# A change to a kernel

A Trainium2 kernel in raw Bass. Each change is traced through the code before it is run; then its result is given, and at the end why.

## The inputs

From the reference program:

~~~python
D_MODEL = 1024
BATCH = 1
SEQ = 256
DEPTH = 2
DEC_BATCH = 1
DEC_SEQ = 1024
PAST_LEN = 256
GRID_W = 64
N_HEADS = 16
HEAD_DIM = D_MODEL // N_HEADS
WIN_H = 8
WIN_W = 16
Q_BW = WIN_W
KEY_BW = 2 * WIN_W
CTX_QBLOCK = 128
D_FF = ((8 * D_MODEL // 3 + 255) // 256) * 256
N_BANDS = 16
PE_DIM = 1 + 2 * N_BANDS
FILT_W = 64
MOD_SHIFT = 0.05
DECAY_MIN = math.log(1e2) / 1.5
DECAY_MAX = math.log(1e2) / 0.3
N_HY = (DEPTH + 1) // 2
N_NA = DEPTH // 2
ALPHA = (2 * DEPTH) ** 0.25
BETA = (8 * DEPTH) ** -0.25
LN_EPS = 1e-5
kernel_name = "hyena_natten_deepnorm_dit_step"
_drawn_inputs = setup_inputs
def setup_inputs(seed: int = 0) -> dict:
    key = jax.random.key(seed)
    ks = iter(jax.random.split(key, 40))
    f32 = jnp.float32
    def nrm(shape, scale):
        return jax.random.normal(next(ks), shape, f32) * scale
    D = D_MODEL
    return {
        "x_prompt": nrm((BATCH, SEQ, D), 1.0),
        "x_sample": nrm((DEC_BATCH, DEC_SEQ, D), 1.0),
        "cache_k": nrm((DEC_BATCH, N_NA, N_HEADS, PAST_LEN, HEAD_DIM), 1.0),
        "cache_v": nrm((DEC_BATCH, N_NA, N_HEADS, PAST_LEN, HEAD_DIM), 1.0),
        "c": nrm((DEC_BATCH, D), 1.0),
        "c_ctx": nrm((D,), 1.0),
        "ada_w": nrm((DEPTH, D, 6 * D), 0.5 * D ** -0.5),
        "ada_b": nrm((DEPTH, 6 * D), 0.02),
        "ln1_g": 1.0 + nrm((DEPTH, D), 0.02),
        "ln1_b": nrm((DEPTH, D), 0.02),
        "ln2_g": 1.0 + nrm((DEPTH, D), 0.02),
        "ln2_b": nrm((DEPTH, D), 0.02),
        "ffn_w_in": nrm((DEPTH, D, 2 * D_FF), D ** -0.5),
        "ffn_w_out": nrm((DEPTH, D_FF, D), BETA * D_FF ** -0.5),
        "hy_w_in": nrm((N_HY, D, 3 * D), D ** -0.5),
        "hy_sconv_w": nrm((N_HY, 3, 3 * D), 3 ** -0.5),
        "hy_sconv_b": nrm((N_HY, 3 * D), 0.02),
        "hy_pe_w1": nrm((N_HY, PE_DIM, FILT_W), PE_DIM ** -0.5),
        "hy_pe_b1": nrm((N_HY, FILT_W), 0.02),
        "hy_pe_w2": nrm((N_HY, FILT_W, FILT_W), FILT_W ** -0.5),
        "hy_pe_b2": nrm((N_HY, FILT_W), 0.02),
        "hy_pe_w3": nrm((N_HY, FILT_W, 2 * D), FILT_W ** -0.5),
        "hy_sin_freq": 1.0 + nrm((N_HY, 2, FILT_W), 0.1),
        "hy_decay": jax.random.uniform(next(ks), (N_HY, 2 * D), f32, DECAY_MIN, DECAY_MAX),
        "hy_bias": nrm((N_HY, D), 1.0),
        "hy_w_out": nrm((N_HY, D, D), BETA * D ** -0.5),
        "na_w_qkv": nrm((N_NA, D, 3 * D), D ** -0.5),
        "na_rpb": nrm((N_NA, N_HEADS, 2 * WIN_H - 1, 2 * WIN_W - 1), 0.1),
        "na_w_out": nrm((N_NA, D, D), BETA * D ** -0.5),
    }
def setup_inputs(seed=0):
    import zlib
    import numpy as np
    out = dict(_drawn_inputs(seed))
    spreads = {}
    factors = {'cache_k': 8.0, 'cache_v': 7.547, 'na_rpb': 64.0}
    for name, (base, spread) in spreads.items():
        noise = np.random.default_rng([zlib.crc32(name.encode()), seed]).standard_normal(out[name].shape)
        drawn = base * np.exp(spread * noise) if base else spread * noise
        out[name] = __import__('jax').numpy.asarray(drawn.astype(out[name].dtype))
    for name, factor in factors.items():
        out[name] = (out[name] * factor).astype(out[name].dtype)
    return out
~~~

## The kernel

This version passes the check below. Parts that the changes do not touch are left out, as marked.

~~~python
import concourse.bass as bass
from concourse import mybir
from collections import namedtuple
from contextlib import ExitStack
import math
import numpy as np
F32 = mybir.dt.float32
F32R = mybir.dt.float32r
BF16 = mybir.dt.bfloat16
ALU = mybir.AluOpType
ACT = mybir.ActivationFunctionType
AX = mybir.AxisListType
# ... lines 13 to 29 left out
RPB_H, RPB_W = 23, 63
# ... lines 31 to 34 left out
E_FILT, E_IN, E_FWD, E_INV, E_OUT, E_FFN, E_QKV = 10, 24, 9, 24, 8, 6 * FC, 24
def hyena_natten_step(nc, t):
    ctx = ExitStack()
    with ctx:
        names = [0]
        def sb(name, shape, dt=F32, where=ctx):
            names[0] += 1
            return where.enter_context(nc.sbuf_tensor(f"{name}_{names[0]}", shape, dt))
        def sem(name, where=ctx):
            names[0] += 1
            if where is ctx:
                return ctx.enter_context(nc.semaphore(f"{name}_{names[0]}"))
            handle = nc.alloc_semaphore(f"{name}_{names[0]}")
            stage_sems.append(handle)
            return handle
# ... lines 50 to 88 left out
        w_loaded = [sem("w_loaded0"), sem("w_loaded1")]
        w_hi, w_split, w_used = sem("w_hi"), sem("w_split"), sem("w_used")
        def at(c, i=None, n=0):
            return c if i is None or n == 0 else i * n + c
        def load_entry(sp, c, src, i=None, n=0, width=1024):
            if c >= 2:
                sp.wait_ge(w_split, at(c - 1, i, n))
            sp.dma_start(raw[:, c % 2, 0:width], src).then_inc(w_loaded[c % 2], 16)
        def split_hi(act, c, i=None, n=0, width=1024):
            s = c % 2
            act.wait_ge(w_loaded[s], at(16 * (c // 2) + 16, i, 8 * n))
            if c >= 2:
                act.wait_ge(w_used, at(c - 1, i, n))
            act.activation(wh[:, s, 0:width], raw[:, s, 0:width], ACT.Copy).then_inc(w_hi, 1)
        def split_lo(pool, c, i=None, n=0, width=1024):
            s = c % 2
            pool.wait_ge(w_hi, at(c + 1, i, n))
            pool.tensor_tensor(wl[:, s, 0:width], raw[:, s, 0:width], wh[:, s, 0:width].bitcast(F32),
                               ALU.subtract).then_inc(w_split, 1)
# ... lines 108 to 119 left out
        def modulation(dve, done, layer, sc, sh, ln):
            m0 = layer * 48
            scale, shift = mod[:, m0 + sc * 8:m0 + sc * 8 + 8, :], mod[:, m0 + sh * 8:m0 + sh * 8 + 8, :]
            dve.tensor_scalar(aff[:, 0, :, :], scale, 1.0, None, ALU.add).then_inc(done, 1)
# ... lines 124 to 126 left out
            else:
                g = ln_p[:, ln, :].unsqueeze(2).to_broadcast([128, 8, 2])
                b = ln_p[:, ln + 1, :].unsqueeze(2).to_broadcast([128, 8, 2])
                dve.tensor_tensor(aff[:, 1, :, :], aff[:, 0, :, :], b, ALU.mult).then_inc(done, 1)
                dve.wait_ge(done, 2)
                dve.tensor_tensor(aff[:, 1, :, :], aff[:, 1, :, :], shift, ALU.add).then_inc(done, 1)
                dve.tensor_tensor(aff[:, 0, :, :], aff[:, 0, :, :], g, ALU.mult).then_inc(done, 1)
                dve.tensor_scalar(axs[:, :, :], ln_p[:, ln:ln + 2, :], ALPHA, None, ALU.mult).then_inc(done, 1)
            dve.wait_ge(done, 5)
        e0 = 0
        t_h, t_l = [x[:, :, :].rearrange("p k t -> p (k t)").rearrange("p (n d) -> p n d", n=10) for x in (a_h, a_l)]
        with stage() as st:
            ei = E_FILT
            base = (nc.sbuf_base + 31) // 32 * 32
            sb("arena_f", [128, 25600], F32, st)
            def place(name, at_byte, shape, dt=F32):
                return nc.alloc_sbuf_tensor_at(f"{name}_f", shape, dt, offset=at_byte).ap()
# ... lines 144 to 173 left out
            pt = st.enter_context(nc.psum_tensor("ps_tr", [128, 512], F32))
            pa = st.enter_context(nc.psum_tensor("ps_ad", [128, 512], F32))
            m_in, c_in, hdb_ok, mlp_mm, arg_ok, dve_s, hd_ok = [
                sem(n, st) for n in ("m_in", "c_in", "hdb_ok", "mlp_mm", "arg_ok", "dve_s", "hd_ok")]
            f_w = [sem(f"f_w{b}", st) for b in range(2)]
            g_out = [sem(f"g_out{b}", st) for b in range(4)]
            ag_in = [sem(f"ag_in{b}", st) for b in range(8)]
            x_in = [sem(f"x_in{k}", st) for k in range(KT)]
            dec_ok, pe_k, win_ok, ker_ok, pq_ok, ph_ok, pl_ok, dft, odd_ok, spec_ev, pe_c, mod_ok = [
                sem(n, st) for n in ("dec_ok", "pe_k", "win_ok", "ker_ok", "pq_ok", "ph_ok", "pl_ok", "dft", "odd_ok", "spec_ev",
                                 "pe_c", "mod_ok")]
            coef, xh_ok, xm_ok, xl_p, xl_v = [sem(n, st) for n in ("coef", "xh_ok", "xm_ok", "xl_p", "xl_v")]
            z_ok, conv, cst, s_ok, fold, tr, th_ok, tl_ok, s_out, x0_out, a_in, cb_in, cb_ok, ad_ok = [
                sem(n, st) for n in ("z_ok", "conv", "cst", "s_ok", "fold", "tr", "th_ok", "tl_ok", "s_out", "x0_out",
# ... lines 188 to 194 stand in the diff
            def gbank(g):
                return pg[1][:, g % 2 * 512:g % 2 * 512 + 512]
            def basis_part(j, hl):
                return bas[j // 5][:, j % 5, hl, :]
            def made_in(s):
# ... lines 200 to 211 left out
            def _(sp):
                for dst, src in ((feats[:, :], t["feats"]), (w1[:, :], t["pe_w1"]), (w2[:, :], t["pe_w2"]),
                                 (fcol[:, :], t["fcol"])):
                    sp.dma_start(dst, src).then_inc(m_in, 16)
                for dst, src in ((cvec[:, :, :], t["cvec"]), (negt[:, :], t["negt"]), (par[:, :], t["par"]),
                                 (ident[:, :], t["ident"])):
                    sp.dma_start(dst, src).then_inc(c_in, 16)
# ... lines 219 to 236 left out
                for s in range(40):
# ... lines 238 to 253 left out
                    if s == 20:
                        load_entry(sp, ei, wsrc(ei))
                        load_entry(sp, ei + 1, wsrc(ei + 1))
                for b in range(4):
                    sp.wait_ge(g_out[b], 320)
                sp.sem_inc(x0_out, 1)
                def load_ada(n):
                    if n >= 2:
                        sp.wait_ge(ad_ok, 2 * n - 2)
                    sp.dma_start(awr[n % 2], t["ada_t"][n, :, :].rearrange("p (a k) -> p a k", k=128)).then_inc(a_in[n % 2], 16)
                sp.wait_ge(dft, 40)
                sp.dma_start(cb[:, :, :], t["crow"]).then_inc(cb_in, 16)
                load_ada(0)
                load_ada(1)
                for i in range(4):
                    for cc in range(2):
# ... lines 270 to 285 stand in the diff
            @block.gpsimd
            def _(pool):
                pool.memset(meanw[:, :], 1.0 / D)
                pool.memset(eps[:, :], EPS)
# ... lines 290 to 315 left out
                split_lo(pool, ei)
                split_lo(pool, ei + 1)
                for k in range(0, KT, 2):
                    x_low(k)
                for i in range(4):
                    for j in range(6):
                        split_lo(pool, ei + 2 + j, i, 6)
            @block.scalar
            def _(act):
                def basis_hi(j):
# ... lines 326 to 329 left out
                    act.activation(basis_part(j, 0)[:, 0:w], raw[:, j % 2, 0:w], ACT.Copy).then_inc(w_hi, 1)
# ... lines 331 to 339 left out
                def pq_high(g):
# ... lines 341 to 345 left out
                    act.activation(pq_h[g // 10 % 2][:, g % 10, :, :], pq[:, g % 2, :, :], ACT.Copy).then_inc(ph_ok, 1)
                def odd_half(s):
# ... lines 348 to 350 left out
                    act.activation(odd[:, s % 2, :], bank(s)[:, 256:512], ACT.Copy).then_inc(odd_ok, 1)
# ... lines 352 to 369 left out
                act.activation(hdb[:, 0, :], hd2[:, 0:128], ACT.Copy).then_inc(hd_ok, 1)
                act.activation(hdb[:, 1, :], hd2[:, LS:LS + 128], ACT.Copy).then_inc(hd_ok, 1)
# ... lines 372 to 379 left out
                for s in range(40):
# ... lines 381 to 391 left out
                    if q == 3 and j < 2:
                        split_hi(act, ei + j)
# ... lines 394 to 397 left out
                def high(i, cc, r):
                    b0, b1, src = TR[r]
                    act.wait_ge(tr, 1 + i * 6 + (3 * cc + r + 1))
                    act.activation(t_h[:, b0:b1, slice(i * 256 + 128 * cc, i * 256 + 128 * cc + 128)],
                                   src[:, 0:128 * (b1 - b0)].rearrange("p (b c) -> p b c", c=128),
                                   ACT.Copy).then_inc(th_ok, 1)
                act.wait_ge(cb_in, 16)
                act.activation(cb[:, :, :], cb[:, :, :], ACT.Silu).then_inc(cb_ok, 1)
                for i in range(4):
# ... lines 407 to 415 stand in the diff
                                dst = za
                            elif role == 1:
                                act.wait_ge(x0_out, 1 + i * 32 + 16 * cc)
                                dst = zb
                            else:
                                act.wait_ge(s_out, i * 32 + (16 * cc + 16))
                                act.wait_ge(fold, i * 2 + (cc + 1))
                                dst = zb
# ... lines 424 to 430 stand in the diff
                dve.wait_ge(m_in, 64)
                for layer, (b, q) in enumerate(((0, 2), (1, 3))):
                    dve.wait_ge(mlp_mm, layer + 1)
                    dve.tensor_scalar(arg[:, :], ps_mlp[0:FILT, 0:TOK], fcol[:, b:b + 1],
                                      fcol[:, q:q + 1], ALU.add, ALU.mult).then_inc(dve_s, 1)
                    dve.wait_ge(dve_s, 5 * layer + 1)
                    dve.tensor_scalar(cyc[:, :], arg[:, :], 1.0 / (2 * math.pi), MAGIC, ALU.mult,
                                      ALU.add).then_inc(dve_s, 1)
# ... lines 439 to 441 left out
                    dve.scalar_tensor_tensor(arg[:, :], cyc[:, :], -TWO_PI_HI, arg[:, :], ALU.mult,
                                             ALU.add).then_inc(dve_s, 1)
                    dve.wait_ge(dve_s, 5 * layer + 4)
                    dve.scalar_tensor_tensor(arg[:, :], cyc[:, :], -TWO_PI_LO, arg[:, :], ALU.mult,
                                             ALU.add).then_inc(dve_s, 1)
# ... lines 447 to 451 left out
                dve.sem_inc(spec_ev, 1)
                dve.sem_inc(conv, 1)
                dve.sem_inc(tl_ok, 1)
                def generate(g):
# ... lines 456 to 458 left out
                    dve.scalar_tensor_tensor(ker, ker, 0.05, gbank(g), ALU.add, ALU.mult).then_inc(ker_ok, 1)
# ... lines 460 to 462 left out
                    dve.tensor_tensor(pq[:, g % 2, 0, :], win[:, g % 2, 0, :], win[:, g % 2, 1, :], ALU.add)
                    dve.tensor_tensor(pq[:, g % 2, 1, :], win[:, g % 2, 0, :], win[:, g % 2, 1, :],
                                      ALU.subtract).then_inc(pq_ok, 1)
                def combine(s):
# ... lines 467 to 471 left out
                    dve.tensor_tensor(gout[:, s % 4, 0, :], even, odd[:, s % 2, :], ALU.add)
                    if j % 2 == 0:
                        ins = dve.tensor_tensor(gout[:, s % 4, 1, :], even, odd[:, s % 2, :], ALU.subtract)
                    else:
                        ins = dve.scalar_tensor_tensor(gout[:, s % 4, 1, :], even, -1.0, odd[:, s % 2, :], ALU.mult, ALU.add)
                    ins.then_inc(spec_ev, 1)
                def x_low(k):
                    dve.wait_ge(xh_ok, k + 1)
                    r = xr[k // 4][:, k % 4, 1, :]
                    for p, (p0, p1) in enumerate(PARTS):
                        ins = dve.tensor_scalar(r[:, p0:p1], r[:, p0:p1], aff[:, 0, k, p:p + 1], aff[:, 1, k, p:p + 1],
                                                ALU.mult, ALU.add)
# ... lines 484 to 489 left out
                for s in range(40):
# ... lines 491 to 493 left out
                    if s == 20:
                        dve.wait_ge(pe_c, 16)
                        dve.tensor_tensor(mod[:, 0:16, :], pa[:, 0:32].rearrange("p (a b) -> p a b", b=2),
                                          adab[:, 0:16].unsqueeze(2).to_broadcast([128, 16, 2]), ALU.add).then_inc(mod_ok, 1)
# ... lines 498 to 503 left out
                def low(i, cc, r):
                    b0, b1, src = TR[r]
                    dve.wait_ge(th_ok, i * 6 + (3 * cc + r + 1))
                    cs = slice(i * 256 + 128 * cc, i * 256 + 128 * cc + 128)
                    dve.tensor_tensor(t_l[:, b0:b1, cs], src[:, 0:128 * (b1 - b0)].rearrange("p (b c) -> p b c", c=128),
                                      t_h[:, b0:b1, cs].bitcast(F32), ALU.subtract).then_inc(tl_ok, 1)
                def ada_rows(tiles):
                    for n in tiles:
                        if n == 0:
                            dve.wait_ge(cb_ok, 1)
                        dve.wait_ge(a_in[n % 2], 16 * (n // 2) + 16)
                        for q in range(2):
                            if n or q:
                                dve.wait_ge(ad_ok, 2 * n + q)
                            dve.tensor_tensor_reduce(out=junk, in0=awr[n % 2], in1=cb[:, q, :].rearrange("p (a k) -> p a k", k=128),
                                                     scale=1.0, scalar=0.0, op0=ALU.mult, op1=ALU.add,
                                                     accum_out=acc_a[:, n, q:q + 1]).then_inc(ad_ok, 1)
                for i in range(4):
                    for cc in range(2):
                        for role in range(3):
# ... lines 524 to 529 stand in the diff
                            for n, (p0, p1) in enumerate(PARTS):
                                ins = dve.scalar_tensor_tensor(z[:, p0 + 1:p1], src[:, p0:p1 - 1], w[:, 0, 0:1],
                                                               z[:, p0 + 1:p1], ALU.mult, ALU.add)
                            ins.then_inc(cst, 1)
                            dve.wait_ge(cst, i * 6 + (j + 1))
                            for n, (p0, p1) in enumerate(PARTS):
                                ins = dve.scalar_tensor_tensor(z[:, p0:p1 - 1], src[:, p0 + 1:p1], w[:, 0, 2:3],
                                                               z[:, p0:p1 - 1], ALU.mult, ALU.add)
                            ins.then_inc(conv, 1)
                            if role == 1:
                                dve.wait_ge(conv, 1 + i * 6 + (j + 1))
                                dve.tensor_tensor(zb[:, :], zb[:, :], za[:, :], ALU.mult).then_inc(s_ok, 1)
                                dve.wait_ge(s_ok, i * 2 + (cc + 1))
                                for p0, p1 in PARTS:
                                    h = (p1 - p0) // 2
                                    back = zb[:, p1 - 1:p0 + h - 1:-1]
# ... lines 546 to 558 stand in the diff
                                              adab[:, 16:40].unsqueeze(2).to_broadcast([128, 24, 2]), ALU.add)
            @block.tensor
            def _(pe):
                def early_tile(m):
                    if m == 0:
# ... lines 564 to 566 left out
                    for k in range(8):
                        last = pe.matmul(pa[:, 2 * m:2 * m + 2], w[:, k * 128:k * 128 + 128], silc[:, k, :],
# ... lines 569 to 580 left out
                def transform(s):
# ... lines 582 to 584 left out
                    if s == 30:
                        pe.sem_inc(w_used, 10)
# ... lines 587 to 621 left out
                pe.sem_inc(tr, 1)
                pe.wait_ge(spec_ev, 41)
                pe.wait_ge(mod_ok, 1)
                def transposes(r):
                    b0, b1, dst = TR[r]
                    for b in range(b0, b1):
                        last = pe.transpose(dst[:, (b - b0) * 128:(b - b0) * 128 + 128], za[:, b * 128:b * 128 + 128],
                                            ident[:, :])
                    last.then_inc(tr, 1)
                for i in range(4):
                    for cc in range(2):
# ... lines 633 to 655 stand in the diff
        w0 = e0
        with stage() as st:
            base = (nc.sbuf_base + 31) // 32 * 32
            sb("arena_c", [128, 25600], F32, st)
            def place(name, at_byte, shape, dt=F32):
                return nc.alloc_sbuf_tensor_at(f"{name}_c", shape, dt, offset=base + at_byte).ap()
            ib_h = place("ib_hi", 0, [128, 18, 512], F32R)
# ... lines 663 to 686 stand in the diff
            def _(sp):
                def load_y(n):
                    if n < E_INV:
                        src = y_d[n // 3, n % 3, :, :, :].rearrange("p f n -> p (f n)")
                        load_entry(sp, e0 + n, src[:, 0:entry_width(n)], width=entry_width(n))
# ... lines 692 to 702 stand in the diff
                        sp.wait_ge(y_out[0], 256)
                        load_y(0)
                        load_y(1)
                    for hf in range(2):
                        sp.wait_ge(y_ok, 2 * f + hf + 1)
                        for pm in range(2):
                            if f < 8:
                                dst = y_d[4 * hf:4 * hf + 4, (pm + f) % 2, :, f, :]
                            else:
                                dst = y_d[4 * hf:4 * hf + 4, 2, :, 2 * (f - 8) + pm, :]
                            sp.dma_start(dst.rearrange("c p n -> p c n"),
                                         yb[:, hf, pm, :].rearrange("p (c n) -> p c n", n=128)).then_inc(y_out[hf], 16)
                for hf in range(2):
                    sp.wait_ge(y_out[hf], 320)
                for c in range(8):
                    if c >= 2:
                        sp.wait_ge(al_ok, c - 1)
                    sp.dma_start(sx[:, c % 2, 0:TOK], s_d[c, :, :]).then_inc(sx_in[c % 2], 16)
                    sp.dma_start(sx[:, c % 2, TOK:2 * TOK], x0_d[c, :, :]).then_inc(sx_in[c % 2], 16)
                    for j in range(3):
                        load_y(3 * c + j + 2)
# ... lines 724 to 739 stand in the diff
                        split_lo(pool, e0 + n, width=entry_width(n))
            @block.scalar
            def _(act):
                for f in range(10):
                    for hf in range(2):
# ... lines 745 to 753 stand in the diff
                        split_hi(act, e0)
                split_hi(act, e0 + 1)
                for c in range(8):
                    for j in range(3):
                        n = 3 * c + j + 2
                        split_hi(act, e0 + n, width=entry_width(n))
# ... lines 760 to 766 stand in the diff
                        if j == 2:
                            act.activation(yt[:, LS:TOK], pi[c % 2][:, 1024:1280], ACT.Copy).then_inc(yp_ok, 1)
                    act.wait_ge(g_ok, c + 1)
                    act.activation(a_h[:, c, :], yt[:, :], ACT.Copy).then_inc(ah_ok, 1)
# ... lines 771 to 792 stand in the diff
                    dve.wait_ge(w_hi, e0 + 3 * c + 1)
                    dve.wait_ge(w_split, e0 + 3 * c)
                    dve.tensor_tensor(wl[:, s, :], raw[:, s, :], wh[:, s, :].bitcast(F32), ALU.subtract).then_inc(w_split, 1)
                for c in range(8):
                    sym = pi[c % 2][:, 0:512]
# ... lines 798 to 803 stand in the diff
                    dve.wait_ge(yp_ok, c + 1)
                    dve.wait_ge(sx_in[c % 2], 32 * (c // 2) + 32)
                    dve.scalar_tensor_tensor(yt[:, :], sx[:, c % 2, 0:TOK], hb_p[:, c:c + 1],
                                             yt[:, :], ALU.mult, ALU.add).then_inc(yb2, 1)
                    dve.wait_ge(yb2, c + 1)
                    dve.tensor_tensor(yt[:, :], yt[:, :], sx[:, c % 2, TOK:2 * TOK], ALU.mult).then_inc(g_ok, 1)
# ... lines 810 to 813 left out
            def _(pe):
                for f in range(9):
                    pe.wait_ge(w_split, ef0 + f + 1)
                    if f >= 2:
                        pe.wait_ge(pr_ok, 2 * f - 2)
                    if f < 8:
                        for pm in range(2):
                            first = 4 * ((pm + f) % 2)
                            last = products(pe, ef0 + f, [
# ... lines 823 to 836 stand in the diff
                        pe.wait_ge(w_split, e0 + 3 * c + j + 1)
                        if j == 0 and c < 2:
                            pe.wait_ge(pr_ok, 18 + 2 * c)
                        elif j == 0:
                            pe.wait_ge(al_ok, c - 1)
                        if j < 2:
                            use = [2 * f + (f + j) % 2 for f in range(8)]
                            last = products(pe, e0 + 3 * c + j, [
                                (f, ib_h[:, u, :], ib_l[:, u, :], out[:, 512 * j:512 * j + 512])
                                for f, u in enumerate(use)], ((0, 512),))
                        else:
                            bh = ib_h[:, 16:18, :].rearrange("p a (b n) -> p (a b) n", n=256)
                            bl = ib_l[:, 16:18, :].rearrange("p a (b n) -> p (a b) n", n=256)
                            last = products(pe, e0 + 3 * c + 2, [
                                (b, bh[:, b, :], bl[:, b, :], out[:, 1024:1280]) for b in range(4)], ((0, 256),))
                        last.then_inc(w_used, 1)
# ... lines 853 to 856 left out
        def stage_rest(layer, e0):
# ... lines 858 to 860 left out
            with stage() as st:
                base = nc.sbuf_base
                sb("arena", [128, 25344], F32, st)
                def place(name, at_byte, shape, dt=F32):
                    return nc.alloc_sbuf_tensor_at(f"{name}_l{layer}", shape, dt, offset=base + at_byte).ap()
# ... lines 866 to 884 left out
                x_in = [sem(f"x_in{k}", st) for k in range(KT)]
                xs_ok, coef1, coef2, xa_ok, y_out = [sem(n, st) for n in ("xs_ok", "coef1", "coef2", "xa_ok", "y_out")]
                silu, gated, hh_ok, hl_ok, out_mm, out_ok = [
                    sem(n, st) for n in ("silu", "gated", "hh_ok", "hl_ok", "out_mm", "out_ok")]
                cb_in, cb_ok, aw_in, ad_ok, aw_in2, ad_ok2, md_ok, md_r = [
                    sem(n, st) for n in ("cb_in", "cb_ok", "aw_in", "ad_ok", "aw_in2", "ad_ok2", "md_ok", "md_r")]
                aw_in = [aw_in, sem("aw_in1", st)]
# ... lines 892 to 895 left out
                n1, n2 = [NORM(u, e, *[sem(f"n{v}_{f}", st) for f in NORM._fields[2:]])
# ... lines 897 to 915 left out
                def _(sp):
                    src = t["x"] if layer == 0 else x_d
                    def load_x(k):
                        sp.dma_start(xt[:, k, :], src[k, :, :]).then_inc(x_in[k], 16)
                    def load_ada(n):
                        if n >= 2:
                            sp.wait_ge(ad_ok, 2 * n - 2)
                        sp.dma_start((aw, aw2)[n % 2][:, :], t["ada_t"][24 + n, :, :]).then_inc(aw_in[n % 2], 16)
# ... lines 924 to 975 left out
                def _(pe):
# ... lines 977 to 995 left out
                    def out_unit(m, ci):
# ... lines 997 to 1009 left out
                        last.then_inc(w_used if ci == 2 else n1.prod, 1)
# ... lines 1011 to 1016 left out
                    def first(j, ci):
# ... lines 1018 to 1022 left out
                        if ci == 2:
                            last.then_inc(w_used, 1)
                    def step_in(i, e, r):
# ... lines 1026 to 1035 left out
                        for j in range(2 if r is None else 0, 4):
# ... lines 1037 to 1042 left out
                            products(pe, e + j, [(k, a_h[:, k, :], a_l[:, k, :], pg[j % 2]) for k in range(KT)],
                                     CHUNKS).then_inc(w_used, 1)
                    def step_out(i, e, r):
                        pe.wait_ge(hl_ok, at(2 * i + 2, r, 4))
                        for m in range(8):
# ... lines 1048 to 1055 left out
                            last.then_inc(w_used if m % 4 == 3 else out_mm, 1)
                    rounds(step_in, step_out, pe)
                    def last_unit(m, ci):
# ... lines 1059 to 1069 left out
                        last.then_inc(w_used if ci == 2 and m % 4 == 3 else n2.prod, 1)
# ... lines 1071 to 1083 left out
                def _(act):
# ... lines 1085 to 1115 left out
                    for k in range(KT):
                        act.wait_ge(x_in[k], 16)
                        if layer == 0:
                            act.activation(xt[:, k, :], xt[:, k, :], ACT.Copy, scale=ALPHA).then_inc(xs_ok, 1)
# ... lines 1120 to 1149 left out
                    def step_in(i, e, r):
                        for k in range(2):
                            act.wait_ge(w_used, at(e + 2 * k + 1, r, 12))
# ... lines 1153 to 1157 left out
                            act.activation(hh[:, i % 2, k, :], sg[:, :], ACT.Copy).then_inc(hh_ok, 1)
# ... lines 1159 to 1190 left out
                def _(pool):
                    def add_x(ln, m, ci):
# ... lines 1193 to 1195 left out
                        if m:
# ... lines 1197 to 1200 left out
                            pool.tensor_tensor(s1[:, c0:c1], prev, xt[:, m, c0:c1], ALU.add).then_inc(ln.s1_ok, 1)
                    def low(ln, ci, ks):
                        c0, c1 = CHUNKS[ORDER[ci]]
                        for k in ks:
                            q = 8 * ci + k
                            pool.wait_ge(ln.hi, q + 1)
                            pool.wait_ge(ln.xm_ok, q + 1)
                            pool.tensor_tensor(a_l[:, k, c0:c1], xm[:, q % 2, 0:c1 - c0], a_h[:, k, c0:c1].bitcast(F32),
                                               ALU.subtract).then_inc(ln.lo, 1)
# ... lines 1210 to 1249 left out
                def _(dve):
                    def accumulate(ln, m, ci):
# ... lines 1252 to 1254 left out
                        if ln.units[n] in ln.ends:
                            dve.wait_ge(w_used, ln.ends[ln.units[n]])
# ... lines 1257 to 1259 left out
                        dve.scalar_tensor_tensor(xt[:, m, c0:c1], bank(n, c1 - c0), mod[:, tile, p:p + 1],
                                                 xt[:, m, c0:c1], ALU.mult, ALU.add).then_inc(ln.acc, 1)
                    def add_square(ln, m, ci):
# ... lines 1263 to 1265 left out
                        if m:
# ... lines 1267 to 1269 left out
                            dve.tensor_tensor(s2[:, c0:c1], s2[:, c0:c1], sq[:, a % 2, 0:c1 - c0],
                                              ALU.add).then_inc(ln.s2_ok, 1)
                    def variance(ln, ci):
# ... lines 1273 to 1276 left out
                        dve.tensor_tensor(cv[:, 0:w], cm[:, 0:w], cm[:, 0:w], ALU.mult).then_inc(ln.cst, 1)
# ... lines 1278 to 1281 left out
                    def inverse(ln, ci):
# ... lines 1283 to 1289 left out
                        dve.scalar_tensor_tensor(diag[:, 0:tiles, :], ident[:, :].unsqueeze(1).to_broadcast([128, tiles, 128]),
                                                 float(D), cr[:, 0:w:2].unsqueeze(2).to_broadcast([128, tiles, 128]),
                                                 ALU.mult, ALU.mult).then_inc(ln.dg, 1)
                    def normalise(ln, ci, k0):
# ... lines 1294 to 1301 left out
                        for k in (k0, k0 + 1):
                            dve.wait_ge(ln.xc, 8 * ci + k + 1)
                            dve.tensor_tensor(xt[:, k, c0:c1], xt[:, k, c0:c1], px[:, 512:512 + c1 - c0],
                                              ALU.mult).then_inc(ln.xn, 1)
# ... lines 1306 to 1328 left out
                    if layer == 0:
                        dve.wait_ge(ad_ok, 16)
                        dve.tensor_tensor(mod[:, 40:48, :], acc_a[:, 0:8, :],
                                          adab[:, 40:48].unsqueeze(2).to_broadcast([128, 8, 2]), ALU.add).then_inc(md_ok, 1)
# ... lines 1333 to 1350 left out
                    dve.sem_inc(out_ok, 8)
                    dve.sem_inc(ad_ok2, 1)
                    def step_in(i, e, r):
                        for k in range(2):
                            if layer == 0 and r is not None:
# ... lines 1356 to 1361 left out
                                if i == 2 and k == 1:
                                    dve.wait_ge(ad_ok2, at(21, r, 20))
                                    tiles = bass.ds(at(48, r, 10), 10)
                                    dve.tensor_tensor(mod[:, tiles, :], acc_a[:, :, :],
                                                      adab[:, tiles].unsqueeze(2).to_broadcast([128, 10, 2]),
                                                      ALU.add).then_inc(md_r, 1)
                            dve.wait_ge(w_used, at(e + 2 * k + 2, r, 12))
                            dve.wait_ge(silu, at(2 * i + k + 1, r, 4))
                            dve.tensor_tensor(sg[:, :], sg[:, :], pg[1][:, 0:TOK], ALU.mult).then_inc(gated, 1)
                    def step_out(i, e, r):
# ... lines 1372 to 1375 left out
                        for m in range(8):
                            if m % 4 == 3:
                                dve.wait_ge(w_used, at(e + m // 4 + 1, r, 12))
# ... lines 1379 to 1407 left out
        def stage_qkv(e0):
            with stage() as st:
# ... lines 1410 to 1418 left out
                c_in, z_out = [[sem(f"{n}{j}", st) for j in range(2)] for n in ("c_in", "z_out")]
                ch_ok, cl_ok, c_out, zf_ok, zh_ok, zl_ok, v_mm, vh_ok, vl_ok, vf_ok = [
                    sem(n, st) for n in ("ch_ok", "cl_ok", "c_out", "zf_ok", "zh_ok", "zl_ok", "v_mm", "vh_ok", "vl_ok", "vf_ok")]
                v_out = [sem("v_out0", st), sem("v_out1", st)]
# ... lines 1423 to 1425 left out
                def _(sp):
                    def cache_in(n):
                        if n < 2:
                            src = t["cache_kt"][8 * n:8 * n + 8, :, :].rearrange("(a h) d k -> (h d) a k", h=2)
                            dst = zf[:, n, 0:1024].rearrange("p (a k) -> p a k", k=256)
                        else:
                            src = t["cache_v"][4 * n - 8:4 * n - 4, :, :, :].rearrange("a k b d -> k a (b d)")
                            dst = zf[:, n - 2, 0:1024].rearrange("p (a k) -> p a k", k=256)
                        sp.dma_start(dst, src).then_inc(c_in[n % 2], 16)
# ... lines 1435 to 1502 left out
                def _(act):
                    act.sem_inc(z_out[0], 1)
                    act.sem_inc(z_out[1], 1)
                    for n in range(4):
                        act.wait_ge(c_in[n % 2], 16 * (n // 2) + 16)
                        act.activation(vwh[:, n, :], zf[:, n % 2, 0:1024], ACT.Copy).then_inc(ch_ok, 1)
# ... lines 1509 to 1611 left out
        with stage() as st:
# ... lines 1613 to 1629 left out
            b_in = [sem("bias_in0", st), sem("bias_in1", st)]
# ... lines 1631 to 1679 left out
            def _(sp):
# ... lines 1681 to 1689 left out
                def load_bias(pair, hh):
                    for r in range(8):
                        table = t["rpb"][pair * 2 + hh, :]
                        src = bass.AP(table.tensor, table.offset + ((r + 1) * RPB_W - 15), [[1, 16], [1, 16 * RPB_W]])
# ... lines 1694 to 1817 left out
            def _(act):
# ... lines 1819 to 1834 left out
                def out_high(i, g):
                    act.wait_ge(pv_mm, group_at(i, PV0 + g + 1))
                    dst, src = views(a_h, i, g)
# ... lines 1838 to 1896 left out
            def _(dve):
# ... lines 1898 to 1923 left out
                def out_low(i, g):
                    dve.wait_ge(oh_ok, group_at(i, g + 1))
                    dst, src = views(a_l, i, g)
# ... lines 1927 to 1957 left out
def host_layout(inputs):
# ... lines 1959 to 1972 left out
    conv = np.concatenate([g["hy_sconv_w"][0], g["hy_sconv_b"]], 0).reshape(4, 3, 8, 128)[:, [1, 2, 0]]
    conv = conv.transpose(3, 2, 1, 0).reshape(128, 96)
# ... lines 1975 to 2018 left out
    inv = []
# ... lines 2020 to 2023 left out
    inv = []
# ... lines 2025 to 2076 left out
~~~

## The check

Each version is built for the chip and then run in the instruction-level simulator with its race detector on. The run must end, and the outputs must be finite and agree with the reference within bounds. A version can fail by a data race, a semaphore race, a deadlock, NaN or inf, wrong values, a read of memory that it has not written, or a refusal by the build. The simulator fills memory that was never written with NaN and refuses most reads of bytes that still belong to an earlier tile. The race detector takes semaphore waits and drains, with what follows from them, as order. Queue order serves between TensorE's matmuls and transposes, except in the row-tile case below; on another engine it does not order a compute instruction's write after an earlier compute instruction's read, whatever the distance. It also counts as data races, when nothing orders them, two engines on one PSUM bank and 32-partition quadrant, reads included; two matmuls from different row tiles of one tiling mode into one bank and quadrant; and two Pool instructions in which different Q7 cores both read or both write the same 16 partitions, the cores being counted from each operand's start partition. A wait on an engine's compute instruction covers its earlier compute instructions. Most reads of SBUF or PSUM bytes last written under another tensor's name are refused, padding included.

## Change 1, to the kernel above

~~~diff
--- before.py
+++ after.py
@@ -188,7 +188,7 @@
                                  "a_in", "cb_in", "cb_ok", "ad_ok")]
             a_in = [a_in, sem("a_in1", st)]
             block = st.enter_context(nc.Block())
-            TR = ((0, 4, pt), (4, 8, pt), (8, 10, pa))
+            TR = ((0, 4, pt), (4, 8, pa), (8, 10, pt))
             ps_mlp = pg[1]
             def bank(s):
                 return pg[0][:, s % 3 * 512:s % 3 * 512 + 512]
@@ -270,16 +270,16 @@
                         for role in range(3):
                             j = 3 * cc + role
                             load_entry(sp, ei + 2 + j, wsrc(i * 6 + (ei + 2 + j)), i, 6)
-                            if i < 3:
-                                for n in ((2, 3), (4,), ())[role]:
-                                    if 8 * i + 4 * cc + n < 24:
-                                        load_ada(8 * i + 4 * cc + n)
+                            if i < 3 and role == 0:
+                                load_ada(8 * i + 4 * cc + 2)
+                                load_ada(8 * i + 4 * cc + 3)
                             if role == 2:
                                 sp.wait_ge(s_ok, i * 2 + (cc + 1))
                                 sp.dma_start(s_d[i * 2 + cc, :, :], zb[:, :]).then_inc(s_out, 16)
                         sp.wait_ge(conv, 1 + i * 6 + (3 * cc + 3))
                         sp.dma_start(x0_d[i * 2 + cc, :, :], zb[:, :]).then_inc(x0_out, 16)
-                        if 8 * i + 4 * cc + 5 < 24:
+                        if 8 * i + 4 * cc + 4 < 24:
+                            load_ada(8 * i + 4 * cc + 4)
                             load_ada(8 * i + 4 * cc + 5)
                 sp.wait_ge(s_out, 128)
                 sp.wait_ge(x0_out, 1 + 128)
@@ -407,9 +407,10 @@
                     for cc in range(2):
                         for role in range(3):
                             j = 3 * cc + role
-                            split_hi(act, ei + 2 + j, i, 6)
                             if role == 2:
                                 high(i, cc, 0)
+                                high(i, cc, 1)
+                            split_hi(act, ei + 2 + j, i, 6)
                             act.wait_ge(w_used, i * 6 + (ei + j + 1))
                             if role == 0:
                                 act.wait_ge(tr, 1 + i * 6 + 3 * cc)
@@ -424,7 +425,6 @@
                             tile = conv_p[:, i * 6 + j:i * 6 + j + 1, :]
                             act.activation(dst[:, :], pg[j % 2][:, 0:TOK], ACT.Identity,
                                            scale=tile[:, 0, 1:2], bias=tile[:, 0, 3:4]).then_inc(z_ok, 1)
-                        high(i, cc, 1)
                         high(i, cc, 2)
             @block.vector
             def _(dve):
@@ -524,6 +524,7 @@
                             j = 3 * cc + role
                             if role == 2:
                                 low(i, cc, 0)
+                                low(i, cc, 1)
                             z, src = (za, zb, zb)[role], pg[j % 2]
                             w = conv_p[:, i * 6 + j:i * 6 + j + 1, :]
                             dve.wait_ge(z_ok, i * 6 + (j + 1))
@@ -546,13 +547,11 @@
                                     dve.tensor_tensor(za[:, p0:p0 + h], zb[:, p0:p0 + h], back, ALU.add)
                                     ins = dve.tensor_tensor(za[:, p0 + h:p1], zb[:, p0:p0 + h], back, ALU.subtract)
                                 ins.then_inc(fold, 1)
-                            if i < 3 and role < 2:
-                                n = 8 * i + 4 * cc
-                                ada_rows(range(n, n + 2) if role == 0 else range(n + 2, n + 3))
-                        low(i, cc, 1)
+                            if i < 3 and role == 0:
+                                ada_rows(range(8 * i + 4 * cc, 8 * i + 4 * cc + 2))
                         low(i, cc, 2)
                         if i < 3:
-                            ada_rows(range(8 * i + 4 * cc + 3, 8 * i + 4 * cc + 4))
+                            ada_rows(range(8 * i + 4 * cc + 2, 8 * i + 4 * cc + 4))
                         if i == 3 and cc == 0:
                             dve.wait_ge(ad_ok, 48)
                             dve.tensor_tensor(mod[:, 16:40, :], acc_a[:, :, :],
@@ -633,23 +632,21 @@
                         for role in range(3):
                             j = 3 * cc + role
                             pe.wait_ge(w_split, i * 6 + (ei + j + 1))
-                            if j >= 2:
+                            if i * 6 + j >= 2:
                                 pe.wait_ge(conv, 1 + i * 6 + (j - 1))
-                            elif role < 2:
-                                pe.wait_ge(conv, 1 + i * 6)
                             for k in range(KT):
                                 if j == 0:
                                     x_done(pe, k)
                                 if role == 2 and k == 7:
                                     pe.wait_ge(fold, i * 2 + (cc + 1))
-                                    pe.wait_ge(tl_ok, 1 + i * 6 + (3 * cc - 1))
+                                    pe.wait_ge(tl_ok, 1 + i * 6 + 3 * cc)
                                     transposes(0)
+                                    transposes(1)
                                 last = products(pe, ei + j, [(k, xk(k, 0), xk(k, 1), pg[j % 2])], CHUNKS,
                                                 k == 0, k == KT - 1)
                                 if k == KT - 1:
                                     last.then_inc(w_used, 1)
                         pe.wait_ge(tl_ok, 1 + i * 6 + (3 * cc + 1))
-                        transposes(1)
                         transposes(2)
         e0 = E_FILT + E_IN
         ef0, e0 = e0, e0 + E_FWD
@@ -663,24 +660,23 @@
             ib_l = place("ib_lo", 36864, [128, 18, 512], F32R)
             gsl = place("g_spec", 73728, [128, 2, 2, 512])
             yb = place("y_spec", 81920, [128, 2, 2, 512])
-            pr = place("y_prod", 90112, [128, 2, 512])
-            ist = place("ib_raw", 94208, [128, 2048])
+            pr = place("y_prod", 90112, [128, 2, 2, 512])
+            ist = place("ib_raw", 98304, [128, 1024])
             sx = place("sx", 73728, [128, 2, 2 * TOK])
             yt = place("yt", 94208, [128, TOK])
             an = place("anti", 99328, [128, 512])
             pf = [st.enter_context(nc.psum_tensor(f"ps_fw{g}", [128, 2048], F32)) for g in range(2)]
             pi = pf
             g_in, y_out = [sem("g_in0", st), sem("g_in1", st)], [sem("y_out0", st), sem("y_out1", st)]
-            pr_ok, y_ok = sem("pr_ok", st), sem("y_ok", st)
+            pr_ok, y_ok, p_mm = sem("pr_ok", st), sem("y_ok", st), sem("p_mm", st)
             b_in, bh_ok, bl_ok, sx_in, an_ok, yp_ok, ya, yb2, g_ok, ah_ok, al_ok = [
                 sem(n, st) for n in ("b_in", "bh_ok", "bl_ok", "sx_in", "an_ok", "yp_ok", "ya", "yb", "g_ok", "ah_ok", "al_ok")]
             sx_in = [sx_in, sem("sx_in1", st)]
             block = st.enter_context(nc.Block())
             def piece(ib, n):
-                return ib[:, 4 * n:4 * n + (4 if n < 4 else 2), :]
-            def raw_piece(n):
-                w = 4 if n < 4 else 2
-                return ist[:, 0:512 * w].rearrange("p (a b) -> p a b", b=512)
+                return ib[:, 2 * n:2 * n + 2, :]
+            def raw_piece():
+                return ist[:, :].rearrange("p (a b) -> p a b", b=512)
             def entry_width(n):
                 return 512 if n < E_INV and n % 3 == 2 else 1024
             @block.sync
@@ -692,11 +688,11 @@
                     else:
                         load_entry(sp, e0 + n, wsrc(w0 + n - E_INV))
                 for f in range(10):
-                    if f < 5:
+                    if f < 9:
                         if f:
                             sp.wait_ge(bl_ok, f)
-                        src = t["inv"][f, :, :] if f < 4 else t["inv_p"]
-                        sp.dma_start(ist[:, 0:src.shape[1]], src).then_inc(b_in, 16)
+                        src = t["inv"][f // 2, :, 1024 * (f % 2):1024 * (f % 2) + 1024] if f < 8 else t["inv_p"]
+                        sp.dma_start(ist[:, :], src).then_inc(b_in, 16)
                     if f < 7:
                         load_entry(sp, ef0 + 2 + f, wsrc(ef0 + 2 + f))
                     if f == 8:
@@ -724,16 +720,16 @@
             @block.gpsimd
             def _(pool):
                 for f in range(10):
+                    if f < 7:
+                        split_lo(pool, ef0 + 2 + f)
+                    if f == 9:
+                        split_lo(pool, e0)
+                        split_lo(pool, e0 + 1)
                     for hf in range(2):
                         pool.wait_ge(pr_ok, 2 * f + hf + 1)
-                        pool.tensor_tensor(yb[:, hf, 0, :], yb[:, hf, 0, :], pr[:, 0, :], ALU.add)
-                        pool.tensor_tensor(yb[:, hf, 1, :], yb[:, hf, 1, :], pr[:, 1, :],
+                        pool.tensor_tensor(yb[:, hf, 0, :], yb[:, hf, 0, :], pr[:, hf, 0, :], ALU.add)
+                        pool.tensor_tensor(yb[:, hf, 1, :], yb[:, hf, 1, :], pr[:, hf, 1, :],
                                            ALU.subtract).then_inc(y_ok, 1)
-                    if f < 7:
-                        split_lo(pool, ef0 + 2 + f)
-                    if f == 7:
-                        split_lo(pool, e0)
-                split_lo(pool, e0 + 1)
                 for n in range(2, E_INV + 2):
                     if n >= E_INV or n % 3:
                         pool.wait_ge(w_split, e0 + n)
@@ -745,9 +741,9 @@
                         if f:
                             act.wait_ge(pr_ok, 2 * f + hf - 1)
                         act.dma_start(gsl[:, hf, :, :], spec[f, :, :, hf * 512:hf * 512 + 512]).then_inc(g_in[hf], 16)
-                    if f < 5:
+                    if f < 9:
                         act.wait_ge(b_in, 16 * f + 16)
-                        act.activation(piece(ib_h, f), raw_piece(f), ACT.Copy).then_inc(bh_ok, 1)
+                        act.activation(piece(ib_h, f), raw_piece(), ACT.Copy).then_inc(bh_ok, 1)
                     if f < 7:
                         split_hi(act, ef0 + 2 + f)
                     if f == 8:
@@ -760,7 +756,7 @@
                         act.wait_ge(w_used, e0 + 3 * c + j + 1)
                         if j == 1:
                             if c == 0:
-                                act.wait_ge(bl_ok, 5)
+                                act.wait_ge(bl_ok, 9)
                             else:
                                 act.wait_ge(al_ok, c)
                             act.activation(an[:, :], pi[c % 2][:, 512:1024], ACT.Copy).then_inc(an_ok, 1)
@@ -771,22 +767,25 @@
             @block.vector
             def _(dve):
                 for f in range(10):
-                    dve.wait_ge(w_used, ef0 + min(f, 8) + 1)
+                    if f < 8:
+                        dve.wait_ge(w_used, ef0 + f + 1)
+                    else:
+                        dve.wait_ge(p_mm, f - 7)
                     for hf in range(2):
                         c0, c1 = hf * 512, hf * 512 + 512
                         p, m = pf[f % 2][:, c0:c1], pf[f % 2][:, 1024 + c0:1024 + c1]
                         dve.wait_ge(g_in[hf], 16 * f + 16)
                         if f:
                             dve.wait_ge(y_out[hf], 32 * f)
-                        if f or hf:
-                            dve.wait_ge(y_ok, 2 * f + hf)
+                        if f:
+                            dve.wait_ge(y_ok, 2 * f + hf - 1)
                         dve.tensor_tensor(yb[:, hf, 0, :], p, gsl[:, hf, 0, :], ALU.mult)
-                        dve.tensor_tensor(pr[:, 0, :], m, gsl[:, hf, 1, :], ALU.mult)
+                        dve.tensor_tensor(pr[:, hf, 0, :], m, gsl[:, hf, 1, :], ALU.mult)
                         dve.tensor_tensor(yb[:, hf, 1, :], m, gsl[:, hf, 0, :], ALU.mult)
-                        dve.tensor_tensor(pr[:, 1, :], p, gsl[:, hf, 1, :], ALU.mult).then_inc(pr_ok, 1)
-                    if f < 5:
+                        dve.tensor_tensor(pr[:, hf, 1, :], p, gsl[:, hf, 1, :], ALU.mult).then_inc(pr_ok, 1)
+                    if f < 9:
                         dve.wait_ge(bh_ok, f + 1)
-                        dve.tensor_tensor(piece(ib_l, f), raw_piece(f), piece(ib_h, f).bitcast(F32),
+                        dve.tensor_tensor(piece(ib_l, f), raw_piece(), piece(ib_h, f).bitcast(F32),
                                           ALU.subtract).then_inc(bl_ok, 1)
                 def first_low(c):
                     s = (e0 + 3 * c) % 2
@@ -798,6 +797,8 @@
                     if c < 7:
                         first_low(c + 1)
                     dve.wait_ge(an_ok, c + 1)
+                    if c == 0:
+                        dve.wait_ge(y_ok, 20)
                     dve.tensor_tensor(yt[:, 0:512], sym, an[:, :], ALU.add)
                     dve.tensor_tensor(yt[:, 1023:511:-1], sym, an[:, :], ALU.subtract).then_inc(ya, 1)
                     dve.wait_ge(ya, c + 1)
@@ -823,14 +824,18 @@
                                 (4 * pm + k, t_h[:, first + k, :], t_l[:, first + k, :],
                                  pf[f % 2][:, pm * 1024:pm * 1024 + 1024]) for k in range(4)], ((0, 512), (512, 1024)))
                     else:
-                        pe.wait_ge(pr_ok, 16)
                         for ab in range(2):
+                            if ab:
+                                pe.wait_ge(pr_ok, 16)
                             for pm in range(2):
                                 last = products(pe, ef0 + 8, [
                                     (4 * ab + 2 * pm + k, t_h[:, 8 + k, :], t_l[:, 8 + k, :],
                                      pf[ab][:, pm * 1024:pm * 1024 + 1024]) for k in range(2)], ((0, 512), (512, 1024)))
-                    last.then_inc(w_used, 1)
-                pe.wait_ge(bl_ok, 5)
+                            last.then_inc(p_mm, 1)
+                        pe.sem_inc(w_used, 1)
+                    if f < 8:
+                        last.then_inc(w_used, 1)
+                pe.wait_ge(bl_ok, 9)
                 for c in range(8):
                     out = pi[c % 2]
                     for j in range(3):
~~~

### Trace

1. The hunks, in order:
- `TR`: blocks 4-8 move to `pa`, blocks 8-10 to `pt`.
- SP: `load_ada` regrouped (`awr`, `a_in`, `ad_ok`).
- ACT: `high(i, cc, 0)` and `high(i, cc, 1)` run before the role-2 `split_hi`.
- DVE: `low` 1 moves to the role-2 start; `ada_rows` become 2+2.
- PE: the `conv` wait is unified, the `tl_ok` wait rises by one, and `transposes(1)` joins `transposes(0)`.
- Inverse stage: `pr` doubles, `ist` shrinks and moves, `p_mm` is new, pieces are two rows wide (nine of them).
- SP loads `ist` for `f < 9`; Pool order of `split_lo` changes; ACT uses `f < 9` and `bl_ok` 9; DVE gets new waits and `pr[:, hf]`; PE splits entry 8 into two halves and adds `pe.sem_inc(w_used, 1)`.

2. `pt` and `pa`. Could transposes overwrite unread data? `tl_ok` starts at 1 and gains 3 per (i,cc). `pe.wait_ge(tl_ok, 1 + i * 6 + 3 * cc)` needs every earlier low: at (0,0) 1, at (0,1) 4, at (3,1) 22. Each low waits for its high through `th_ok`, so both readers are finished. `transposes(2)` rewrites `pt` after `3 * cc + 1` lows, so low 0 and high 0 are done. `pa` held the early modulation columns; DVE read them before `mod_ok`, and `pe.wait_ge(mod_ok, 1)` closes that. ACT on `pa` beside PE on `pt` touches different banks.

3. Does the role-2 cycle lock? ACT's high 0 wants `tr` at 2 for (0,0). PE reaches it at k=7 after `fold` 1, which comes from DVE role 1. PE's role-2 weights are entry ei+2, split during role 0. The split ACT now delays is entry ei+4, used later, and its `w_used` wait needs the role-2 product anyway. DVE's lows 0 and 1 precede its conv, and need only the two highs. High 2 wants `tr` 4, given after low 0. No cycle.

4. `za` and the conv banks. ACT's role 0 waits `tr, 1 + i * 6 + 3 * cc`, so all three transposes of the previous half have read `za`. Product N=6i+j reuses the bank of N-2; `conv` starts at 1, and count N is needed for products 0..N-2. The line asks 1+6i+j-1 = N. At i=1: j=0 gives 6, j=1 gives 7. For N=0 and 1 the earlier `spec_ev` 41 wait stands; the removed wait was for 1, given at once by `dve.sem_inc(conv, 1)`.

5. Ada rows, b=8i+4cc. Rows 0,1 are preloaded. Role 0 loads b+2 (ad_ok 2b+2) and b+3 (2b+4), met by rows b,b+1 at DVE's role-0 end. The half ends with b+4 (2b+6) and b+5 (2b+8), met by rows b+2,b+3 after low 2. First trip: waits 2,4,6,8. Middle b=12: loads 14,15,16,17. Last b=20: loads 22,23, none after. Total 24 rows, 48 increments, equal to `ad_ok` 48. SP blocking in role 0 needs only DVE's role-0 conv, whose weights are already split. The half-end wait needs only already loaded work. Closed.

6. Space in the inverse stage: `pr` 90112+8192=98304; `ist` 98304+4096=102400, and the arena is 25600*4=102400. Nine two-row pieces cover 18 rows; `inv` halves are 0:1024 and 1024:2048, and the tail piece was already two rows of 512.

7. Aliases. `sx` ends at 94208 and covers `gsl`, `yb` and `pr[:, 0]`. SP has waited for `y_ok` 20 through its last `2 * f + hf + 1`, and `y_out` 320, before the first `sx` DMA. `yt[:, 0:1024]` covers 94208-98304, which is `pr[:, 1]`. DVE's new `y_ok` 20 wait orders Pool's reads first. `yt[:, LS:TOK]` is 98304-99328 and `an` 99328-101376, both over `ist`; ACT waited `bl_ok` 9 in j=1, before either write, and each `bl_ok` follows its `bh_ok`, so ACT's own reads count too.

8. `ist` reuse. SP waits `bl_ok` f for f=1..8, then loads; ACT waits 16f+16; DVE waits `bh_ok` f+1. Increments total nine each, matching PE's `bl_ok` 9. One DMA is in flight at a time.

9. `pr` and `yb` by half. DVE at (f,hf) waits `y_ok` 2f+hf-1, exactly Pool's completion of (f-1,hf): f=1 gives 1,2; f=5 gives 9,10; f=9 gives 17,18. `y_out[hf]` 32f orders the outgoing read. Pool waits `pr_ok` 2f+hf+1 on the last of four DVE writes.

10. Does Pool's new order lock? At f it first waits the split of ef0+2+f. ACT needs `pr_ok` 2f, `b_in` f, and PE product f. DVE f-1 needs at most `y_ok` 2f-2, from Pool f-2. `b_in` f needs SP past f-1, thus Pool f-1. PE f uses an entry split at Pool f-2. At f=9, Pool needs ACT's split of e0+1, which needs `pr_ok` 18, the load at SP f=8, and `w_used` e0 from PE; none needs Pool f=9. SP's load of e0+1 needs entry ef0+8 split, done at Pool f=6. No cycle.

11. PSUM for entry 8. Half 0 writes `pf[0]` after `pr_ok` 14, so DVE f=6 has read it; half 1 writes `pf[1]` after 16, so f=7 has. DVE f=8 waits `p_mm` 1 and f=9 waits 2, each on the last matmul. `pi[0]` then waits `pr_ok` 18 and `pi[1]` 20. No shared bank.

12. Is `pe.sem_inc(w_used, 1)` a completion signal? It gives ef0+9, which `split_hi(act, e0 + 1)` waits for before overwriting `wh` slot (ef0+10)%2, entry ef0+8's slot. ACT's other wait, `pr_ok` 18, implies only `p_mm` 1, so half 1's reads rest on the bare increment. The Trainium skill (PSUM page) says an increment on a sequencer nop can fire with a matmul in flight. Whether this call emits such an instruction is not printed. The check states that a wait on an engine's compute instruction covers its earlier compute instructions, and this increment stands after the matmuls on PE's queue. Under that rule the overwrite is ordered; a residual risk remains.

13. Count order of `w_used`: half 1 starts only after `pr_ok` 16, and DVE f=7 had waited `w_used` ef0+8, so product 7's increment has landed. No counting ambiguity.

14. Weighing: bank reuse, row counts, aliases and queue cycles all close. The riskiest access is ACT's write of `wh` for e0+1, closed by `pe.sem_inc(w_used, 1)` as the check counts order; if it did not count, the first failure would be a data race. The forecast is a pass.

Verdict before the run: it passes the check (chance of passing: 70 in 100).

### Result

The version failed with a data race.

~~~text
RaceCondition: Single-core race (core 0)
WRITE(w_hi_2) without proper synchronization with prior op READ(w_hi_2) which is PE instruction #3250, but this WRITE is only synchronized with PE instructions through #3246.
Prior Instruction I-6338 :  PE Matmult out=[dt.float32@ps_fw1_set+512:[[2048, 128], [1, 512]]] in=[dt.float32r@a_lo_13_set+8704:[[10240, 128], [1, 512]], dt.float32r@w_hi_2_set+512:[[2048, 128], [1, 128]]] start_tensor_calc=False stop_tensor_calc=False tile_size=(128, 128) tile_position=(0, 0) 
Current Instruction I-5487 : ACT Activation wait:S[w_used_18]>=43 out=[dt.float32r@w_hi_2_set:[[2048, 128], [1, 1024]]] in=[dt.float32@w_raw_1_set:[[2048, 128], [1, 1024]], 0, 1, 0] func=ActivationFunctionType.Copy  update:S[w_hi_16]++1
~~~

## Trying a fix

The message names ACT's write of `w_hi` slot 0 behind `w_used` 43, which is `ef0 + 9`, so it is `split_hi(act, e0 + 1)` for entry 44. PE instruction #3250 reads that slot for entry 42 and writes `ps_fw1`, the second half of the split product. ACT is ordered only through PE #3246. The added `pe.sem_inc(w_used, 1)` supplies the 43rd count, but it does not signal matmul completion. ACT's `pr_ok` 18 wait reaches only half 0, through `p_mm` 1. Step 12 raised this risk, then closed it wrongly. The repair puts the count on the last half-1 matmul. Half 0 keeps `p_mm`, and DVE at `f` 9 waits for `w_used` instead, so ACT, DVE and everything after them share one true completion.

~~~diff
--- before.py
+++ after.py
@@ -768,8 +768,8 @@
             def _(dve):
                 for f in range(10):
-                    if f < 8:
-                        dve.wait_ge(w_used, ef0 + f + 1)
+                    if f == 8:
+                        dve.wait_ge(p_mm, 1)
                     else:
-                        dve.wait_ge(p_mm, f - 7)
+                        dve.wait_ge(w_used, ef0 + min(f, 8) + 1)
                     for hf in range(2):
                         c0, c1 = hf * 512, hf * 512 + 512
@@ -832,6 +832,5 @@
                                     (4 * ab + 2 * pm + k, t_h[:, 8 + k, :], t_l[:, 8 + k, :],
                                      pf[ab][:, pm * 1024:pm * 1024 + 1024]) for k in range(2)], ((0, 512), (512, 1024)))
-                            last.then_inc(p_mm, 1)
-                        pe.sem_inc(w_used, 1)
+                            last.then_inc(w_used if ab else p_mm, 1)
                     if f < 8:
                         last.then_inc(w_used, 1)
~~~

The last half-1 matmul now raises `w_used` to 43, so both ACT's overwrite of `wh` and the `wl` split behind it follow every read of entry 42. The total of `w_used` is unchanged. DVE takes half 0 at `p_mm` 1 and half 1 at `w_used` 43; half 1 needs only `pr_ok` 16, so no cycle appears. The remaining risk is a second fault later in the inverse stage, among the moved `yt`, `pr` and `ist` bytes, which looks small. Chance of passing: 88 in 100.

The patched version passed the check.

The run confirms that the count on the last half-1 matmul orders ACT's overwrite; the patched version was not run on a chip. The patch cures the fault and keeps the split product, giving up only `p_mm`'s second count. "half 1 needs only `pr_ok` 16" is false: `pe.wait_ge(w_split, ef0 + f + 1)` precedes it too, still without a cycle. "moved `yt`, `pr`" is false: `yt` stays at 94208, and `pr` still starts at 90112 and only doubles in size.

## Why change 1 failed

The deciding rule is in the Trainium skill's PSUM page: the sequencer waits only for earlier instructions to be dispatched, so a semaphore increment of its own is no completion signal, while one attached to a matmul is. Before the change `last.then_inc(w_used, 1)` stood on entry 8's last matmul and protected the slot. On a chip ACT could overwrite weights while matmuls read them (not run).

The trace in hindsight. Step 12 found the exact place, the slot, the entry and the page's rule, then closed it wrongly. It said "this increment stands after the matmuls on PE's queue" and applied the rule that a wait on an engine's compute instruction covers its earlier compute instructions. It left open whether `pe.sem_inc(w_used, 1)` emits a sequencer instruction, yet counted it as an engine instruction; the cited page separates semaphore operations, which run on the sequencer, from those. The printed code showed the increment moved off `last`, whose `last.then_inc(p_mm, 1)` only DVE awaited.

Step 14 repeated the error by naming that line as what closes the write. Step 13 is right that product 7's increment has landed, but that says nothing of entry 8. Step 12 was correct that `pr_ok` 18 implies only `p_mm` 1. The patched version passed with no other line altered, so no second fault lay behind this one for the check.

In step 7, "`sx` ends at 94208" is correct: two slots of 2*TOK fp32, with TOK = 1280, take 20480 bytes from 73728, which gives 94208.

To carry over. When a change replaces an increment attached to the last matmul by a bare `sem_inc`, with no drain of PE and no wait by PE that covers that matmul in between, treat it as no completion signal, and check whether every waiter that overwrites the operands, or that reads or overwrites the result, has another wait on that matmul or on a later one.
